# A change to a kernel

A Trainium2 kernel in raw Bass. Each change is traced through the code before it is run; then its result is given, and at the end why.

## The inputs

From the reference program:

~~~python
D_MODEL = 2048
BATCH = 1
SEQ = 256
DEPTH = 2
N_MIXERS = 2
N_HEADS = 16
HEAD_DIM = D_MODEL // N_HEADS
ATTN_WIDTH = N_HEADS * HEAD_DIM
MOBA_BLOCK = 256
MOBA_TOPK = 3
Q_CHUNK = 8
ROPE_THETA = 10000.0
CONV_WIDTH = D_MODEL
CONV_K = 31
RMS_EPS = 1e-6
LN_EPS = 1e-5
NEG = -1e30
N_ATTN_LAYERS = (DEPTH + 1) // 2
N_CONV_LAYERS = DEPTH // 2
kernel_name = "hybrid_moba_conformer_sandwich"
_drawn_inputs = setup_inputs
def setup_inputs(seed: int = 0) -> dict:
    key = jax.random.key(seed)
    ks = jax.random.split(key, 16)
    f32 = jnp.float32
    nrm = lambda k, shape, scale: jax.random.normal(k, shape, f32) * scale
    return {
        "x": nrm(ks[0], (BATCH, SEQ, D_MODEL), 1.0),
        "pre_norm_g": 1.0 + nrm(ks[1], (DEPTH, D_MODEL), 0.05),
        "post_norm_g": 1.0 + nrm(ks[2], (DEPTH, D_MODEL), 0.05),
        "attn_w_in": nrm(ks[3], (N_ATTN_LAYERS, D_MODEL, 4 * ATTN_WIDTH), D_MODEL ** -0.5),
        "attn_w_out": nrm(ks[4], (N_ATTN_LAYERS, ATTN_WIDTH, D_MODEL), ATTN_WIDTH ** -0.5),
        "conv_w_in": nrm(ks[5], (N_CONV_LAYERS, D_MODEL, 3 * CONV_WIDTH), D_MODEL ** -0.5),
        "conv_b_in": nrm(ks[6], (N_CONV_LAYERS, 2 * CONV_WIDTH), 0.02),
        "conv_w_dw": nrm(ks[7], (N_CONV_LAYERS, CONV_K, CONV_WIDTH), CONV_K ** -0.5),
        "conv_b_dw": nrm(ks[8], (N_CONV_LAYERS, CONV_WIDTH), 0.02),
        "conv_ln_g": 1.0 + nrm(ks[9], (N_CONV_LAYERS, CONV_WIDTH), 0.05),
        "conv_ln_b": nrm(ks[10], (N_CONV_LAYERS, CONV_WIDTH), 0.02),
        "conv_w_out": nrm(ks[11], (N_CONV_LAYERS, CONV_WIDTH, D_MODEL), CONV_WIDTH ** -0.5),
        "conv_b_out": nrm(ks[12], (N_CONV_LAYERS, D_MODEL), 0.02),
    }
def setup_inputs(seed=0):
    import zlib
    import numpy as np
    out = dict(_drawn_inputs(seed))
    spreads = {}
    factors = {'conv_b_in': 4.332, 'conv_ln_b': 4.847}
    for name, (base, spread) in spreads.items():
        noise = np.random.default_rng([zlib.crc32(name.encode()), seed]).standard_normal(out[name].shape)
        drawn = base * np.exp(spread * noise) if base else spread * noise
        out[name] = __import__('jax').numpy.asarray(drawn.astype(out[name].dtype))
    for name, factor in factors.items():
        out[name] = (out[name] * factor).astype(out[name].dtype)
    return out
~~~

## The kernel

This version passes the check below. Parts that the changes do not touch are left out, as marked.

~~~python
import numpy as np
from contextlib import ExitStack
import concourse.bass as bass
from concourse import mybir
P = 128
SEQ = 256
D = 2048
MT = SEQ // P
KT = D // P
NCOL = 512
SL_K = 2
SLICES = KT // SL_K
RING = 4
LOADS = 4
# ... lines 15 to 17 left out
TAPS = 31
PAD = TAPS - 1
UW = PAD + SEQ
SCALE = float(P) ** -0.5
RMS_EPS = 1e-6
LN_EPS = 1e-5
S_QKVZ = 0
S_OUT0 = S_QKVZ + 4 * NG * SLICES
S_AG = S_OUT0 + NG * SLICES
S_Z = S_AG + 2 * NG * SLICES
S_OUT1 = S_Z + NG * SLICES
# ... lines 29 to 41 stand in the diff
BLK = 32
BIASED_AT = {(0, 20): 1, (1, 14): 2, (2, 9): 3, (3, 5): 4, (4, 2): 5, (4, 26): 6, (5, 22): 7}
# ... lines 44 to 52 left out
OUT0_LAST = (19, 21, 23, 31)
OUT0_EVICT = (23, 25, 27)
# ... lines 55 to 62 stand in the diff
    ctx = ExitStack()
    with ctx:
        def sem(name):
            return ctx.enter_context(nc.semaphore(name))
        arena = ctx.enter_context(nc.sbuf_tensor("arena", [P, 207 * 256], f32))
        KB = 1024
        base = nc.sbuf_base - 207 * KB
        def at(name, offset, shape, dt=f32):
            size = 4
            for n in shape[1:]:
                size *= n
            if dt == mybir.dt.bfloat16:
                size //= 2
            assert offset + size <= 207 * KB, name
            return nc.alloc_sbuf_tensor_at(name, shape, dt, offset=base + offset)
        raw = at("raw", 0, [P, LOADS, 4, NCOL])
        w_hi = at("w_hi", 32 * KB, [P, RING, SL_K, NCOL], f32r)
        w_lo = at("w_lo", 48 * KB, [P, RING, SL_K, NCOL], f32r)
        xrow = at("xrow", 64 * KB, [P, MT, D])
        A = 80 * KB
        xT_hi = at("xT_hi", A, [P, KT, SEQ], f32r)
        xT_lo = at("xT_lo", A + 16 * KB, [P, KT, SEQ], f32r)
        gpost0 = at("gpost0", A, [P, D])
# ... lines 86 to 91 stand in the diff
        y1 = at("y1", B, [P, MT, D])
        zT = at("zT", B, [P, KT - G, SEQ])
        gpost1 = at("gpost1", A + 16 * KB, [P, D])
        bout = at("bout", A + 24 * KB, [P, D])
# ... lines 96 to 109 left out
        vT_hi = at("vT_hi", Dr, [P, KT, SEQ], f32r)
        vT_lo = at("vT_lo", Dr + 16 * KB, [P, KT, SEQ], f32r)
        C = 176 * KB
        v_row = at("v_row", C, [P, MT, NCOL])
        z_row = at("z_row", C + 4 * KB, [P, MT, NCOL])
        u_row = at("u_row", C + 8 * KB, [P, MT, NCOL])
        pT = at("pT", C + 12 * KB, [P, G, 3 * P])
# ... lines 117 to 125 stand in the diff
        sin_t = at("sin_t", C + 23 * KB + 512, [P, MT, P])
        ident = at("ident", C + 24 * KB + 512, [P, P])
        mask = at("mask", C + 25 * KB, [P, P])
        small = at("small", C + 25 * KB + 512, [P, 128])
        idle = at("idle", C + 26 * KB + 512, [P, P], mybir.dt.bfloat16)
# ... lines 131 to 146 left out
        acc = ctx.enter_context(nc.psum_tensor("acc", [P, 2, MT, NCOL], f32))
        X = [ctx.enter_context(nc.psum_tensor(f"X{i}", [P, NCOL], f32)) for i in range(4)]
        raw_ready = [sem(f"raw_ready{i}") for i in range(LOADS)]
        hi_ready = [sem(f"hi_ready{i}") for i in range(RING)]
# ... lines 151 to 154 left out
        first_used = [sem(f"first_used{i}") for i in range(RING)]
        rows_out = sem("rows_out")
# ... lines 157 to 175 stand in the diff
        xlo_ready = sem("xlo_ready")
        ssq_ready = sem("ssq_ready")
# ... lines 178 to 192 left out
        x1_ready = [sem("x1_ready0"), sem("x1_ready1")]
# ... lines 194 to 237 left out
        def hi_of(first, it, s):
            return w_first[s][0][:] if apart(first, it, s) else w_hi[:, s % RING]
        def lo_of(first, it, s):
# ... lines 241 to 250 stand in the diff
                return 16 * n + 16 * (n - S_AG // 2 // LOADS)
            return 16 * n + (16 * ((S_Z - S_AG) // 2 // LOADS) if first > S_AG else 0)
        @block.sync
        def _(sp):
            def load(first, it, per, j, w, col, k_group=None):
                u = first // 2 + j
                slot = u % LOADS
                if first or not isinstance(it, int) or it or j >= LOADS:
                    for i in (0, 1):
                        sp.wait_ge(lo_ready[(2 * u + i) % RING],
                                   rounds(first - 2 * LOADS, it, per, 2 * j + i))
                kg = j % 4 if k_group is None else k_group
                sp.dma_start(raw[:, slot], cols(w)[:, 4 * kg:4 * kg + 4, bass.ds(col, NCOL)]
# ... lines 264 to 299 stand in the diff
                for j in range(16):
                    load(S_QKVZ, g, 32, j, w_in0[0], g * NCOL + (j // 4) * D)
            for j in range(16):
                n, part = OUT0_ORDER[2 * j]
                load(S_OUT0, 0, 32, j, w_out0[0], n * NCOL, part // 2)
                if j == 3:
                    sp.wait_ge(w_used[RING - 1], rounds(S_OUT0, 0, 0, -1))
                    sp.dma_start(gpost0[:], post_g[0:1].to_broadcast([P, D])).then_inc(gpost0_in, 16)
            def pair_load(i, j):
                    u = S_AG // 2 + j
                    for r in (0, 1):
                        old = 2 * j + r - 2 * LOADS
                        if not isinstance(i, int):
                            sp.wait_ge(lo_ready[old % RING], rounds(S_AG, i, 16, old))
                        elif 0 <= old < RING:
                            sp.wait_ge(first_lo[old], 1)
                        else:
                            sp.wait_ge(lo_ready[old % RING], rounds(S_AG - 2 * LOADS, 0, 16, 2 * j + r))
# ... lines 318 to 323 left out
            for j in range(8):
                pair_load(0, j)
                if j == 6:
                    sp.wait_ge(w_used[RING - 1], rounds(S_OUT0, 0, 0, 4 * SLICES - 1))
                    sp.dma_start(brow[:], b_in[0:1].to_broadcast([P, 2 * D])).then_inc(bias_in, 16)
# ... lines 329 to 334 left out
            for j in range(16):
                n, part = OUT1_ORDER[2 * j]
                load(S_OUT1, 0, 32, j, w_out1[0], n * NCOL, part // 2)
                if j == 5:
                    sp.wait_ge(w_used[RING - 1], rounds(S_OUT1, 0, 0, -1))
                    sp.dma_start(gpost1[:], post_g[1:2].to_broadcast([P, D])).then_inc(bcast1_in, 16)
                    sp.dma_start(bout[:], b_out[0:1].to_broadcast([P, D])).then_inc(bcast1_in, 16)
            ov = out.rearrange("b (m p) n -> p (b m) n", p=P)
            n = 0
            for m in range(MT):
                for c in OUT_PARTS[m]:
                    n += 1
                    sp.wait_ge(o_ready, n)
                    sp.dma_start(ov[:, m, c], xrow[:, m, c]).then_inc(stored, 16)
            sp.wait_ge(stored, 16 * n)
        @block.tensor
        def _(pe):
            def row_products(first, s, m, hi, lo):
                par = ((first + s) // SLICES) % 2
                a, rows = acc[:, par, m], slice(m * P, (m + 1) * P)
# ... lines 355 to 361 left out
            def slice_products(first, it, per, s, hi, lo, place=None, banks=None):
                slot = s % RING
                block_no, part = place or (s // SLICES, s % SLICES)
                par = (first // SLICES + block_no) % 2
                pe.wait_ge(lo_ready[slot], rounds(first, it, per, s))
                order = [(i, m) for i in range(SL_K) for m in range(MT)]
                for n, (i, m) in enumerate(order):
                    k = SL_K * part + i
                    rows = slice(m * P, (m + 1) * P)
# ... lines 371 to 375 left out
                last.then_inc(w_used[slot], 1)
            def pair_T(rows, bank, tile):
                for i in range(2):
                    for m in range(MT):
                        last = nc.tensor.transpose(bank[:, i * SEQ + m * P:i * SEQ + (m + 1) * P],
                                                   rows[:, m, (tile + i) * P:(tile + i + 1) * P], ident[:])
                return last
            def row_T(h, m):
                pe.wait_ge(x1_ready[m], h + 1)
                for i in range(2):
                    last = nc.tensor.transpose(X[h % 4][:, i * SEQ + m * P:i * SEQ + (m + 1) * P],
                                               xrow[:, m, (2 * h + i) * P:(2 * h + i + 1) * P], ident[:])
                last.then_inc(xT_done, 1)
            def acc_free(b):
# ... lines 390 to 392 left out
                if 16 <= o < 20:
# ... lines 394 to 418 stand in the diff
                passes = [(xT_hi, w_hi, ((xhi_ready, n), (hi_ready[slot], rounds(S_QKVZ, 0, 0, h)))),
                          (xT_lo, w_hi, ((xlo_ready, n),)),
                          (xT_hi, w_lo, ((lo_ready[slot], rounds(S_QKVZ, 0, 0, h)),))]
                for p, (xs, ws, needs) in enumerate(passes):
                    for which, count in needs:
                        pe.wait_ge(which, count)
                    for i in range(SL_K):
                        k = SL_K * h + i
                        for m in range(MT):
                            last = nc.tensor.matmul(acc[:, 0, m], xs[:, k, m * P:(m + 1) * P],
                                                    ws[:, slot, i], start=(k == 0 and p == 0), stop=False)
                last.then_inc(w_used[slot], 1)
# ... lines 431 to 437 stand in the diff
                    for which, count in needs:
                        pe.wait_ge(which, count)
                    for m in range(MT):
                        last = nc.tensor.matmul(acc[:, 0, m], xs[:, t, m * P:(m + 1) * P], ws[:, slot, t % 2],
                                                start=(t == 0 and p == 0), stop=False)
# ... lines 443 to 475 stand in the diff
                nc.tensor.matmul(s[:, P:2 * P], qT[:, h, P:SEQ], kT[:, h, 0:P], start=True, stop=True)
# ... lines 477 to 489 left out
            def group(g, first):
                for s in range(SLICES if first else 0, 4 * SLICES):
                    if s % SLICES == 0 and not (first and s < 2 * SLICES):
                        pe.wait_ge(rows_out, 4 * g + s // SLICES - 1)
# ... lines 494 to 511 stand in the diff
                        for h in range(G):
# ... lines 513 to 532 left out
            last.then_inc(row0_done, 1)
# ... lines 534 to 539 stand in the diff
            acc_free(20)
            def first_rows(h, m):
                pe.wait_ge(first_lo[h], 1)
                pe.wait_ge(xlo_ready, units(h, m))
                last = row_products(S_AG, h, m, xT_hi, xT_lo)
# ... lines 545 to 555 left out
            row_T(2, 1)
# ... lines 557 to 570 stand in the diff
                    pe.wait_ge(upad_ready, h)
                pair_T(ag_row[:, buf], X[0], 0).then_inc(agT_done, 1)
# ... lines 573 to 631 left out
            def last_products(m):
                for s in range(4 * SLICES - RING, 4 * SLICES):
                    slot = s % RING
                    pe.wait_ge(lo_ready[slot], rounds(S_OUT1, 0, 0, s))
                    for i in range(SL_K):
                        k = SL_K * (s % SLICES) + i
                        rows = slice(m * P, (m + 1) * P)
# ... lines 639 to 647 left out
        def _(act):
            def high(first, it, per, s):
                u = first // 2 + s // 2
                slot = s % RING
# ... lines 652 to 660 left out
                if first or not isinstance(it, int) or it or s >= RING:
                    act.wait_ge(w_used[slot], rounds(first, it, per, s) - 1)
                nc.scalar.activation(w_hi[:, slot], raw[:, u % LOADS, 2 * half:2 * half + 2], ACT.Copy
                                     ).then_inc(hi_ready[slot], 1)
            def block_rows(first, it, per, s, dst, scale, func=ACT.Copy):
                act.wait_ge(w_used[RING - 1], rounds(first, it, per, s))
                par = ((first + s) // SLICES) % 2
                for m in range(MT):
# ... lines 669 to 675 stand in the diff
                    t = 2 * h + c
                    last = nc.scalar.activation(
# ... lines 678 to 712 stand in the diff
                    act.wait_ge(tile_in[t], 16)
                nc.scalar.activation(w_hi[:, h, c], raw[:, 0, t], ACT.Copy
                                     ).then_inc(hi_ready[h] if c else tile_whi, 1)
            for h in range(SLICES):
                if h < FINE:
# ... lines 718 to 732 stand in the diff
                for b in range(2):
                    last = nc.scalar.activation(uT_hi[:, bass.ds(g * 4 + 2 * b, 2)], uT[:, 2 * b:2 * b + 2], ACT.Copy)
# ... lines 735 to 742 left out
            def exponentials(g, h, first):
# ... lines 744 to 746 left out
                for m in range(MT):
                    c = slice(0, P) if m == 0 else slice(P, 3 * P)
                    last = nc.scalar.activation(probs[:, h, c], X[h][:, c], ACT.Exp, bias=neg_max[:, h, m:m + 1],
                                                scale=SCALE, accum_out=row_sum[:, h, m:m + 1])
                last.then_inc(p_ready, 1)
            def group(g, first):
                for s in range(SLICES + LEAD if first else 0, 4 * SLICES):
# ... lines 754 to 763 stand in the diff
                        block_rows(S_QKVZ, g, 32, 7, q_row, rms[0])
# ... lines 765 to 798 left out
            def row_squares(n, m):
                act.wait_ge(x1_ready[m], 2 * n + 2)
# ... lines 801 to 808 left out
            row_high(2, 1)
# ... lines 810 to 826 stand in the diff
                act.wait_ge(rows_out, 20 + e + 1)
# ... lines 828 to 831 left out
            def first_taps(e):
# ... lines 833 to 838 stand in the diff
                act.wait_ge(upad_ready, e + 1)
                if e >= 2:
                    act.wait_ge(conv_done, 2 * (e - 1))
                for c in range(2):
                    t = 2 * e + c
                    last = nc.scalar.activation(conv_bank(e)[:, c * SEQ:(c + 1) * SEQ], u_pad[:, t, 0:SEQ], ACT.Identity,
                                                scale=taps[:, t:t + 1], bias=vec[:, V_BDW + t:V_BDW + t + 1])
# ... lines 846 to 859 left out
            def final_high(n):
                act.wait_ge(t_ready, n + 1)
                nc.scalar.activation(vT_hi[:, 4 * n:4 * n + 4], cT[:, 4 * n:4 * n + 4], ACT.Copy).then_inc(vhi_ready, 1)
# ... lines 863 to 895 left out
        def _(dve):
            def low(first, it, per, s):
                u = first // 2 + s // 2
                slot = s % RING
# ... lines 900 to 902 left out
                else:
                    dve.wait_ge(hi_ready[slot], rounds(first, it, per, s))
                nc.vector.tensor_tensor(lo_of(first, it, s), raw[:, u % LOADS, 2 * half:2 * half + 2],
                                        hi_of(first, it, s).bitcast(f32), ALU.subtract
                                        ).then_inc(first_lo[s] if apart(first, it, s) else lo_ready[slot], 1)
            def row_low(h, m):
                dve.wait_ge(xhi_ready, units(h, m))
                for c in range(2):
                    t, rows = 2 * h + c, slice(m * P, (m + 1) * P)
                    last = nc.vector.scalar_tensor_tensor(
                        out=xT_lo[:, t, rows], in0=X[h % 4][:, c * SEQ + m * P:c * SEQ + (m + 1) * P],
# ... lines 914 to 927 stand in the diff
            def mean_of_parts(ready, count):
                dve.wait_ge(ssq_ready, ready)
                nc.vector.reduce_sum(mean_sum, ssq, AX.X).then_inc(sum_ready, 1)
                dve.wait_ge(sum_ready, count)
                mean_square(mean_sum)
# ... lines 933 to 946 stand in the diff
                dve.wait_ge(ready, n)
                nc.vector.tensor_tensor(w_lo[:, h, c], raw[:, 0, t], w_hi[:, h, c].bitcast(f32), ALU.subtract
                                        ).then_inc(lo_ready[h] if c else tile_wlo, 1)
            for h in range(SLICES):
                if h < FINE:
# ... lines 952 to 958 stand in the diff
            mean_of_parts(8, 1)
# ... lines 960 to 1015 left out
            def maxima(g, h):
# ... lines 1017 to 1022 left out
                nc.vector.reduce_max(row_max[:, h, 1:2], X[h][:, P:3 * P], AX.X).then_inc(max_ready, 1)
# ... lines 1024 to 1064 left out
            def mean_but_last(ready, count):
                dve.wait_ge(ssq_ready, ready)
                nc.vector.reduce_sum(mean_sum, ssq[:, :, 0:NG - 1], AX.X).then_inc(sum_ready, 1)
                dve.wait_ge(sum_ready, count)
                nc.vector.tensor_scalar(mean_part, mean_sum, 1.0 / D, RMS_EPS, ALU.mult, ALU.add
                                        ).then_inc(part_ready, 1)
            def mean_with_last(ready, part):
                dve.wait_ge(ssq_ready, ready)
                dve.wait_ge(part_ready, part)
                nc.vector.scalar_tensor_tensor(out=mean_sq, in0=ssq[:, :, NG - 1], scalar=1.0 / D, in1=mean_part,
                                               op0=ALU.mult, op1=ALU.add).then_inc(ms_ready, 1)
# ... lines 1076 to 1088 left out
            def row_residual(m, hs):
                for h in hs:
                    c = slice(h * SEQ, (h + 1) * SEQ)
                    nc.vector.scalar_tensor_tensor(
                        out=xrow[:, m, c], in0=y0[:, m, c], scalar=rms[1][:, m:m + 1], in1=xrow[:, m, c],
                        op0=ALU.mult, op1=ALU.add).then_inc(x1_ready[m], 1)
# ... lines 1095 to 1111 left out
            row_low(1, 1)
            row_residual(1, (6, 7))
# ... lines 1114 to 1120 stand in the diff
            nc.vector.memset(u_pad[:, :, 0:PAD], 0.0).then_inc(pad_set, 1)
            mean_of_parts(24, 3)
            dve.wait_ge(pad_set, 1)
            def rows_biased(e):
                dve.wait_ge(w_used[RING - 1], rounds(S_AG, 0, 16, SLICES * e + SLICES - 1))
# ... lines 1126 to 1131 stand in the diff
                for m in range(MT):
                    last = nc.vector.scalar_tensor_tensor(
                        out=ag_row[:, e % 2, m].rearrange("p (h c) -> p h c", h=2),
                        in0=acc[:, (S_AG // SLICES + e) % 2, m].rearrange("p (h c) -> p h c", h=2),
                        scalar=rms[2][:, m:m + 1], in1=b, op0=ALU.mult, op1=ALU.add)
                last.then_inc(rows_out, 1)
            def glu(e):
                dve.wait_ge(sig_ready, e + 1)
                a = ag_row[:, e % 2, :, 0:SEQ]
                nc.vector.tensor_tensor(a, a, sig[:, e % 2], ALU.mult).then_inc(glu_ready, 1)
            def conv_tap(h, c, k):
# ... lines 1143 to 1147 left out
                else:
                    dve.wait_ge(conv_step, h * 2 * (TAPS - 2) + 2 * (k - 2) + c + 1)
# ... lines 1150 to 1163 left out
            def row_stats(n):
                for m in range(MT):
                    if n == NG - 1:
                        dve.wait_ge(cR_done, MT * n + m + 1)
                        rows = X[3 - 3 * m][:]
                    else:
                        dve.wait_ge(c_ready, MT * n + m + 1)
                        rows = c_row[:, m, n * NCOL:(n + 1) * NCOL]
                    nc.vector.bn_stats(bn[:, m, n], rows).then_inc(bn_ready, 1)
# ... lines 1173 to 1187 left out
            def normalise(n):
# ... lines 1189 to 1192 left out
                nc.vector.tensor_tensor(c, c, wide[0], ALU.subtract).then_inc(centred, 1)
                dve.wait_ge(centred, n + 1)
                nc.vector.tensor_tensor(c, c, wide[1], ALU.mult).then_inc(norm_ready, 1)
# ... lines 1196 to 1207 left out
            def final_low(n):
                dve.wait_ge(vhi_ready, n + 1)
                nc.vector.tensor_tensor(vT_lo[:, 4 * n:4 * n + 4], cT[:, 4 * n:4 * n + 4],
                                        vT_hi[:, 4 * n:4 * n + 4].bitcast(f32), ALU.subtract).then_inc(vlo_ready, 1)
# ... lines 1212 to 1240 left out
            def out1_gained(n, m):
                dve.wait_ge(y_ready, MT * n + m + 1)
                c = slice(n * NCOL, (n + 1) * NCOL)
                nc.vector.tensor_tensor(yg1[:, m, c], y1[:, m, c], gpost1[:, c], ALU.mult).then_inc(yg_ready, 1)
# ... lines 1245 to 1255 left out
            def last_residual(m, c):
                nc.vector.scalar_tensor_tensor(
                    out=xrow[:, m, c], in0=yg1[:, m, c], scalar=rms[3][:, m:m + 1], in1=xrow[:, m, c],
                    op0=ALU.mult, op1=ALU.add).then_inc(o_ready, 1)
            def last_mean(ready, m):
                dve.wait_ge(ssq_ready, ready)
# ... lines 1262 to 1278 left out
        def _(pool):
# ... lines 1280 to 1282 left out
            def inverse_root(out_, in_, power, ready, count, done):
                pool.wait_ge(ready, count)
# ... lines 1285 to 1310 left out
            def low(first, it, per, s):
                u = first // 2 + s // 2
                slot = s % RING
                half = s % 2
                pool.wait_ge(hi_ready[slot], rounds(first, it, per, s))
                nc.gpsimd.tensor_tensor(w_lo[:, slot], raw[:, u % LOADS, 2 * half:2 * half + 2],
                                        w_hi[:, slot].bitcast(f32), ALU.subtract).then_inc(lo_ready[slot], 1)
# ... lines 1318 to 1336 left out
def kernel(x, pre_norm_g, post_norm_g, attn_w_in, attn_w_out, conv_w_in, conv_b_in, conv_w_dw, conv_b_dw,
           conv_ln_g, conv_ln_b, conv_w_out, conv_b_out):
    import concourse.bacc as bacc
    from concourse.bass_utils import run_bass_kernel_spmd
# ... lines 1341 to 1351 stand in the diff
    arrays, args = {}, {}
    for name, value in ins.items():
        a = np.ascontiguousarray(value)
        arrays[f"in_{name}"] = a
        args[name] = nc.dram_tensor(f"in_{name}", a.shape, mybir.dt.from_np(a.dtype), kind="ExternalInput").ap()
    args["out"] = nc.dram_tensor("out", (1, SEQ, D), mybir.dt.float32, kind="ExternalOutput").ap()
# ... lines 1358 to 1360 left out
~~~

## The check

Each version is built for the chip and then run in the instruction-level simulator with its race detector on. The run must end, and the outputs must be finite and agree with the reference within bounds. A version can fail by a data race, a semaphore race, a deadlock, NaN or inf, wrong values, a read of memory that it has not written, or a refusal by the build. The simulator fills memory that was never written with NaN and refuses most reads of bytes that still belong to an earlier tile. The race detector takes semaphore waits and drains, with what follows from them, as order. Queue order serves between TensorE's matmuls and transposes, except in the row-tile case below; on another engine it does not order a compute instruction's write after an earlier compute instruction's read, whatever the distance. It also counts as data races, when nothing orders them, two engines on one PSUM bank and 32-partition quadrant, reads included; two matmuls from different row tiles of one tiling mode into one bank and quadrant; and two Pool instructions in which different Q7 cores both read or both write the same 16 partitions, the cores being counted from each operand's start partition. A wait on an engine's compute instruction covers its earlier compute instructions. Most reads of SBUF or PSUM bytes last written under another tensor's name are refused, padding included.

## Change 1, to the kernel above

~~~diff
--- before.py
+++ after.py
@@ -29,13 +29,14 @@
 V_PRE0, V_PRE1, V_BA, V_BG, V_BDW, V_LNG, V_LNB = range(0, 7 * KT, KT)
 NPRE = 2 * KT
 NVEC = 5 * KT
+X_CHUNKS = ((0, 1), (1, 2), (2, 4), (4, 8), (8, KT))
 ROOT_AT = 27
 STAT_AT = 25
 ROWS_AT = (7, 9, 11, 23)
 LEAD = 2
 SPLIT_AFTER = ((), (), (2,), (3,), (4, 5), (6,), (7, 8), (9,))
 FINE = 2
-SQUARES_AFTER = (1, 2, 3, 5)
+SQUARES_AFTER = (4, 5, 6)
 STAGED = 4
 OUT_PARTS = ([slice(c, c + NCOL) for c in range(0, D, NCOL)],
              [slice(0, 768), slice(768, 1408), slice(1408, 1792), slice(1792, D)])
@@ -55,8 +56,7 @@
 TURN_Q, TURN_K = 15, 24
 SCORES_AT = 26
 TURN_P, VALUES_AT, GATE_ROWS_AT, TURN_U, SPLIT_U = 2, 4, 7, 8, 13
-DW_ROWS = TAPS * KT // 4
-def build(nc, x, pre_g, post_g, w_in0, w_out0, w_in1, b_in, w_dw, b_dw, ln_g, ln_b, w_out1, b_out,
+def build(nc, x, x_cols, vectors, tap_cols, post_g, w_in0, w_out0, w_in1, b_in, w_out1, b_out,
           rope_cos, rope_sin, identity, causal, out):
     f32, f32r = mybir.dt.float32, mybir.dt.float32r
     ALU, ACT, AX = mybir.AluOpType, mybir.ActivationFunctionType, mybir.AxisListType
@@ -86,6 +86,7 @@
         B = 112 * KB
         uT_hi = at("uT_hi", B, [P, KT, SEQ], f32r)
         uT_lo = at("uT_lo", B + 16 * KB, [P, KT, SEQ], f32r)
+        x_col = at("x_col", B, [P, KT, SEQ])
         c_row = at("c_row", B, [P, MT, D])
         brow = at("brow", B + 16 * KB, [P, 2 * D])
         z_row1 = at("z_row1", B + 16 * KB, [P, MT, D])
@@ -117,9 +118,6 @@
         cT = at("cT", C, [P, KT, SEQ])
         uT = at("uT", C + 27 * KB, [P, G, SEQ])
         junk1 = at("junk1", C + 16 * KB, [P, NCOL])
-        vec_rows = at("vec_rows", C, [NVEC, P])
-        dw_rows = at("dw_rows", C + 512, [DW_ROWS, 4, P])
-        pre_rows = at("pre_rows", C + 2 * KB + 512, [NPRE, P])
         vec = at("vec", C + 20 * KB, [P, NPRE + NVEC])
         taps = at("taps", C + 20 * KB + 512, [P, TAPS * KT])
         cos_t = at("cos_t", C + 22 * KB + 512, [P, MT, P])
@@ -157,19 +155,17 @@
         acc_read = sem("acc_read")
         tile_in = [sem(f"tile_in{i}") for i in range(2 * FINE - 1)]
         half_in = sem("half_in")
-        x_in = [sem(f"x_in{i}") for i in range(6)]
-        tile_xhi, tile_xlo = sem("tile_xhi"), sem("tile_xlo")
+        x_in = [sem(f"x_in{i}") for i in range(2)]
+        col_in = [sem(f"col_in{i}") for i in range(len(X_CHUNKS))]
+        tile_xhi = [sem("tile_xhi0"), sem("tile_xhi2")]
+        tile_xlo = sem("tile_xlo")
         tile_whi, tile_wlo = sem("tile_whi"), sem("tile_wlo")
-        tile_T = sem("tile_T")
         ident_in = sem("ident_in")
-        pre_in = sem("pre_in")
         vec_in = sem("vec_in")
-        dw_in = sem("dw_in")
+        taps_in = sem("taps_in")
         rope_in = sem("rope_in")
         gpost0_in = sem("gpost0_in")
         bcast1_in = sem("bcast1_in")
-        vec_T = sem("vec_T")
-        vec_ready = sem("vec_ready")
         const_set = sem("const_set")
         xT_done = sem("xT_done")
         xhi_ready = sem("xhi_ready")
@@ -241,10 +237,14 @@
             return w_first[s][1][:] if apart(first, it, s) else w_lo[:, s % RING]
         def units(h, m):
             return SLICES + (RING * m + h + 1 if h < RING else RING + h + 1)
-        def x_chunk(h):
-            return h if h < 4 else 2 + h // 2
+        def col_chunk(t):
+            return next(i for i, (_, end) in enumerate(X_CHUNKS) if t < end)
+        def units_T(h, m):
+            return units(h, m) - SLICES
         def of_tile(t, even, pair, count):
             return (even, t // 2 + 1) if t % 2 == 0 else (pair, count)
+        def of_tile_x(t, count):
+            return (tile_xhi[t // 2], 1) if t % 2 == 0 else (xhi_ready, count)
         def loaded(first, it, per, s):
             n = it * (per // 2 // LOADS) + (first + s) // 2 // LOADS + 1
             if first == S_AG:
@@ -264,36 +264,33 @@
                              ).then_inc(raw_ready[slot], 16)
             xv = x.rearrange("b (m p) n -> p (b m) n", p=P)
             wv = cols(w_in0[0])
-            def x_load(first, last):
-                c = slice(first * SEQ, (last + 1) * SEQ)
-                sp.dma_start(xrow[:, :, c], xv[:, :, c]).then_inc(x_in[x_chunk(first)], 16)
+            def x_load(i):
+                c = slice(i * D // 2, (i + 1) * D // 2)
+                sp.dma_start(xrow[:, :, c], xv[:, :, c]).then_inc(x_in[i], 16)
             def w_load(n, first, last, done):
                 k = 2 * SL_K * n
                 sp.dma_start(raw[:, n, first:last + 1], wv[:, k + first:k + last + 1, 0:NCOL]).then_inc(done, 16)
-            sp.dma_start(ident[:], identity).then_inc(ident_in, 16)
-            x_load(0, 0)
+            def col_load(i):
+                a, b = X_CHUNKS[i]
+                sp.dma_start(x_col[:, a:b], x_cols[:, a:b]).then_inc(col_in[i], 16)
             w_load(0, 0, 0, tile_in[0])
             w_load(0, 1, 1, tile_in[1])
-            x_load(1, 1)
             w_load(0, 2, 2, tile_in[2])
             w_load(0, 3, 3, raw_ready[0])
-            x_load(2, 2)
+            col_load(3)
             w_load(1, 0, 1, half_in)
-            x_load(3, 3)
             w_load(1, 2, 3, raw_ready[1])
-            x_load(4, 5)
+            col_load(4)
             load(S_QKVZ, 0, 32, 2, w_in0[0], 0)
-            x_load(6, 7)
             load(S_QKVZ, 0, 32, 3, w_in0[0], 0)
+            x_load(0)
+            x_load(1)
             load(S_QKVZ, 0, 32, 4, w_in0[0], D)
-            for v, rows, src in ((V_BA, 2 * KT, b_in), (V_BDW, KT, b_dw), (V_LNG, KT, ln_g), (V_LNB, KT, ln_b)):
-                sp.dma_start(vec_rows[v - NPRE:v - NPRE + rows, :], src.rearrange("l (t c) -> (l t) c", c=P)
-                             ).then_inc(vec_in, 16)
             sp.dma_start(cos_t[:], rope_cos).then_inc(rope_in, 16)
             sp.dma_start(sin_t[:], rope_sin).then_inc(rope_in, 16)
             sp.dma_start(mask[:], causal).then_inc(rope_in, 16)
-            sp.dma_start(dw_rows[:], w_dw[0].rearrange("k (t c) -> (k t) c", c=P)
-                         .rearrange("(q r) c -> r q c", r=DW_ROWS)).then_inc(dw_in, 16)
+            sp.dma_start(ident[:], identity).then_inc(ident_in, 16)
+            sp.dma_start(taps[:], tap_cols).then_inc(taps_in, 16)
             for j in range(5, 16):
                 load(S_QKVZ, 0, 32, j, w_in0[0], (j // 4) * D)
             with sp.Fori(1, NG) as g:
@@ -394,25 +391,11 @@
                     pe.wait_ge(acc_read, o - 15)
                 if o >= 32:
                     pe.wait_ge(y_ready, MT * (o - 31))
-            def input_T(layer, h):
-                if layer == 0:
-                    pe.wait_ge(x_in[x_chunk(h)], 16)
-                    if h == 1:
-                        pe.wait_ge(vec_ready, 1)
-                    if h >= 4:
-                        pe.wait_ge(xlo_ready, h - 3)
-                else:
-                    for m in range(MT):
-                        pe.wait_ge(x1_ready[m], h + 1)
-                    pe.wait_ge(xlo_ready, units(h - 4, 1))
-                if layer == 0 and h < FINE:
-                    for t in (2 * h, 2 * h + 1):
-                        for m in range(MT):
-                            last = nc.tensor.transpose(X[t][:, m * P:(m + 1) * P], xrow[:, m, t * P:(t + 1) * P],
-                                                       ident[:])
-                        last.then_inc(xT_done if t % 2 else tile_T, 1)
-                else:
-                    pair_T(xrow, X[h % 4], 2 * h).then_inc(xT_done, 1)
+            def input_T(h):
+                for m in range(MT):
+                    pe.wait_ge(x1_ready[m], h + 1)
+                pe.wait_ge(xlo_ready, units(h - 4, 1))
+                pair_T(xrow, X[h % 4], 2 * h).then_inc(xT_done, 1)
             def staged_products(h):
                 slot = h % RING
                 n = h + 1
@@ -431,7 +414,7 @@
             def tile_products(t):
                 slot = t // 2
                 n = t // 2 + 1
-                passes = [(xT_hi, w_hi, (of_tile(t, tile_xhi, xhi_ready, n), of_tile(t, tile_whi, hi_ready[slot], 1))),
+                passes = [(xT_hi, w_hi, (of_tile_x(t, n), of_tile(t, tile_whi, hi_ready[slot], 1))),
                           (xT_lo, w_hi, (of_tile(t, tile_xlo, xlo_ready, n),)),
                           (xT_hi, w_lo, (of_tile(t, tile_wlo, lo_ready[slot], 1),))]
                 for p, (xs, ws, needs) in enumerate(passes):
@@ -443,33 +426,20 @@
                 if t % 2:
                     last.then_inc(w_used[slot], 1)
             def first_block():
-                tile_products(0)
-                input_T(0, 1)
-                tile_products(1)
-                tile_products(2)
-                input_T(0, 2)
-                tile_products(3)
-                input_T(0, 3)
+                for t in range(2 * FINE):
+                    tile_products(t)
                 for h in range(FINE, SLICES):
                     if h < STAGED:
                         staged_products(h)
                     else:
                         pe.wait_ge(xlo_ready, h + 1)
                         slice_products(S_QKVZ, 0, 32, h, xT_hi, xT_lo)
-                    if h + 2 < SLICES:
-                        input_T(0, h + 2)
             def keep_clock(n):
                 for _ in range(n):
                     nc.tensor.matmul(acc[:, 0, 0], idle[:], idle[:].rearrange("p (o c) -> p o c", o=1)
                                      .to_broadcast([P, NCOL // P, P]), start=True, stop=True)
             pe.wait_ge(const_set, 1)
-            keep_clock(4)
-            pe.wait_ge(ident_in, 16)
-            pe.wait_ge(pre_in, 16)
-            nc.tensor.transpose(X[3][:, 0:NPRE], pre_rows[:], ident[0:NPRE, 0:NPRE]).then_inc(vec_T, 1)
-            keep_clock(3)
-            input_T(0, 0)
-            keep_clock(2)
+            keep_clock(8)
             first_block()
             def scores(g, h):
                 s = X[h]
@@ -494,18 +464,8 @@
                     slice_products(S_QKVZ, g, 32, s, xT_hi, xT_lo)
                     if s == VALUES_AT and not first:
                         values(g - 1)
-                    if s == 9 and first:
-                        pe.wait_ge(vec_in, 16 * 4)
-                        nc.tensor.transpose(X[1][:, 0:NVEC], vec_rows[:], ident[0:NVEC, 0:NVEC])
-                        pe.wait_ge(dw_in, 16)
-                        for q in range(4):
-                            last = nc.tensor.transpose(X[0][:, q * DW_ROWS:(q + 1) * DW_ROWS], dw_rows[:, q, :],
-                                                       ident[0:DW_ROWS, 0:DW_ROWS])
-                        last.then_inc(vec_T, 1)
                     if s == SCORES_AT:
-                        if first:
-                            pe.wait_ge(vec_ready, 2)
-                        else:
+                        if not first:
                             pe.wait_ge(u_ready, g)
                         pe.wait_ge(qT_ready, 4 * (g + 1))
                         pe.wait_ge(kT_ready, 4 * (g + 1))
@@ -534,6 +494,7 @@
             for s in last_slices:
                 if s == last_slices[-1]:
                     pe.wait_ge(ulo_ready, NG)
+                    pe.wait_ge(ident_in, 16)
                     row_T(0, 0)
                     row_T(1, 0)
                 row_products(S_OUT0, s, 1, uT_hi, uT_lo).then_inc(w_used[s % RING], 1)
@@ -557,14 +518,14 @@
             first_rows(1, 1)
             row_T(3, 1)
             first_rows(2, 1)
-            input_T(1, 4)
+            input_T(4)
             first_rows(3, 1)
-            input_T(1, 5)
+            input_T(5)
             for h in range(RING, SLICES):
                 pe.wait_ge(xlo_ready, units(h, 1))
                 slice_products(S_AG, 0, 16, h, xT_hi, xT_lo)
                 if h + 2 < SLICES:
-                    input_T(1, h + 2)
+                    input_T(h + 2)
             def conv_input_pair(h, buf, first):
                 pe.wait_ge(glu_ready, h + 1)
                 if not first:
@@ -669,7 +630,7 @@
                     last = nc.scalar.activation(dst[:, m], acc[:, par, m], func, scale=scale[:, m:m + 1])
                 last.then_inc(rows_out, 1)
             def row_high(h, m):
-                act.wait_ge(xT_done, units(h, m))
+                act.wait_ge(xT_done, units_T(h, m))
                 if h == RING - 1:
                     act.wait_ge(acc_read, NG)
                 for c in range(2):
@@ -678,35 +639,40 @@
                         xT_hi[:, t, m * P:(m + 1) * P], X[h % 4][:, c * SEQ + m * P:c * SEQ + (m + 1) * P], ACT.Copy,
                         scale=vec[:, V_PRE1 + t:V_PRE1 + t + 1])
                 last.then_inc(xhi_ready, 1)
-            def input_high(layer, n, vcol):
-                act.wait_ge(xT_done, units(n, 1) if layer else n + 1)
+            def input_high(n):
+                act.wait_ge(xT_done, units_T(n, 1))
                 for c in range(2):
                     t = 2 * n + c
                     last = nc.scalar.activation(
                         xT_hi[:, t], X[n % 4][:, c * SEQ:(c + 1) * SEQ], ACT.Copy,
-                        scale=vec[:, vcol + t:vcol + t + 1])
+                        scale=vec[:, V_PRE1 + t:V_PRE1 + t + 1])
+                last.then_inc(xhi_ready, 1)
+            def column_high(h):
+                act.wait_ge(col_in[col_chunk(2 * h)], 16)
+                for t in (2 * h, 2 * h + 1):
+                    last = nc.scalar.activation(xT_hi[:, t], x_col[:, t], ACT.Copy,
+                                                scale=vec[:, V_PRE0 + t:V_PRE0 + t + 1])
                 last.then_inc(xhi_ready, 1)
             def squares(junk, row, m, n, before):
                 if before:
                     act.wait_ge(ssq_ready, before)
                 nc.scalar.activation(junk, row, ACT.Square, accum_out=ssq[:, m, n:n + 1]).then_inc(ssq_ready, 1)
-            act.dma_start(pre_rows[:], pre_g.rearrange("l (t c) -> (l t) c", c=P)).then_inc(pre_in, 16)
-            act.wait_ge(vec_T, 1)
-            nc.scalar.activation(vec[:, 0:NPRE], X[3][:, 0:NPRE], ACT.Copy).then_inc(vec_ready, 1)
-            act.wait_ge(vec_ready, 1)
+            def col_load(i):
+                a, b = X_CHUNKS[i]
+                act.dma_start(x_col[:, a:b], x_cols[:, a:b]).then_inc(col_in[i], 16)
+            col_load(0)
+            act.dma_start(vec[:], vectors).then_inc(vec_in, 16)
+            col_load(1)
+            col_load(2)
+            act.wait_ge(vec_in, 16)
             def input_squares(junk, n, m, before):
                 squares(junk, xrow[:, m, n * NCOL:(n + 1) * NCOL], m, n, before)
-            def wait_columns(n):
-                for i in sorted({x_chunk(2 * n), x_chunk(2 * n + 1)}):
-                    act.wait_ge(x_in[i], 16)
             def tile_high(t):
                 h, c = t // 2, t % 2
                 if t:
-                    ready, n = of_tile(t, tile_T, xT_done, h + 1)
-                    act.wait_ge(ready, n)
-                    nc.scalar.activation(xT_hi[:, t], X[t][:, 0:SEQ], ACT.Copy,
-                                         scale=vec[:, V_PRE0 + t:V_PRE0 + t + 1]
-                                         ).then_inc(xhi_ready if c else tile_xhi, 1)
+                    act.wait_ge(col_in[col_chunk(t)], 16)
+                    nc.scalar.activation(xT_hi[:, t], x_col[:, t], ACT.Copy, scale=vec[:, V_PRE0 + t:V_PRE0 + t + 1]
+                                         ).then_inc(xhi_ready if c else tile_xhi[h], 1)
                 if t == 2 * FINE - 1:
                     act.wait_ge(raw_ready[0], 16)
                 else:
@@ -718,15 +684,15 @@
                     tile_high(2 * h)
                     tile_high(2 * h + 1)
                 else:
-                    input_high(0, h, V_PRE0)
+                    column_high(h)
                 for s in SPLIT_AFTER[h]:
                     high(S_QKVZ, 0, 32, s)
                 if h in SQUARES_AFTER:
                     n = SQUARES_AFTER.index(h)
-                    wait_columns(n // 2)
+                    act.wait_ge(x_in[n // 4], 16)
                     input_squares(junk0[:], n // 2, n % 2, n)
             for n in range(len(SQUARES_AFTER), SLICES):
-                wait_columns(n // 2)
+                act.wait_ge(x_in[n // 4], 16)
                 input_squares(junk0[:], n // 2, n % 2, n)
             def heads_high(g):
                 act.wait_ge(uT_ready, 4 * (g + 1))
@@ -754,10 +720,6 @@
                     high(S_QKVZ, g, 32, s)
                     if not first:
                         group_end(s, g - 1)
-                    if s == 12 and first:
-                        act.wait_ge(vec_T, 2)
-                        nc.scalar.activation(vec[:, NPRE:NPRE + NVEC], X[1][:, 0:NVEC], ACT.Copy)
-                        nc.scalar.activation(taps[:], X[0][:, 0:TAPS * KT], ACT.Copy).then_inc(vec_ready, 1)
                     if s == 11:
                         if first:
                             act.wait_ge(rms_ready, 1)
@@ -810,17 +772,17 @@
             high(S_AG, 0, 16, RING)
             row_high(3, 1)
             high(S_AG, 0, 16, RING + 1)
-            input_high(1, 4, V_PRE1)
+            input_high(4)
             row_squares(3, 0)
             high(S_AG, 0, 16, RING + 2)
-            input_high(1, 5, V_PRE1)
+            input_high(5)
             row_squares(0, 1)
             high(S_AG, 0, 16, RING + 3)
             row_squares(1, 1)
-            input_high(1, 6, V_PRE1)
+            input_high(6)
             high(S_AG, 0, 16, SLICES)
             row_squares(2, 1)
-            input_high(1, 7, V_PRE1)
+            input_high(7)
             high(S_AG, 0, 16, SLICES + 1)
             row_squares(3, 1)
             def sigmoids(e):
@@ -833,6 +795,7 @@
                 act.wait_ge(agT_done, e + 1)
                 if e == 0:
                     act.wait_ge(pad_set, 1)
+                    act.wait_ge(taps_in, 16)
                 for c in range(2):
                     last = nc.scalar.activation(u_pad[:, 2 * e + c, PAD:UW], X[0][:, c * SEQ:(c + 1) * SEQ], ACT.Copy)
                 last.then_inc(upad_ready, 1)
@@ -914,14 +877,21 @@
                         scalar=vec[:, V_PRE1 + t:V_PRE1 + t + 1], in1=xT_hi[:, t, rows].bitcast(f32),
                         op0=ALU.mult, op1=ALU.subtract)
                 last.then_inc(xlo_ready, 1)
-            def input_low(layer, n, vcol):
-                dve.wait_ge(xhi_ready, units(n, 1) if layer else n + 1)
+            def input_low(n):
+                dve.wait_ge(xhi_ready, units(n, 1))
                 for c in range(2):
                     t = 2 * n + c
                     last = nc.vector.scalar_tensor_tensor(
                         out=xT_lo[:, t], in0=X[n % 4][:, c * SEQ:(c + 1) * SEQ],
-                        scalar=vec[:, vcol + t:vcol + t + 1], in1=xT_hi[:, t].bitcast(f32),
+                        scalar=vec[:, V_PRE1 + t:V_PRE1 + t + 1], in1=xT_hi[:, t].bitcast(f32),
                         op0=ALU.mult, op1=ALU.subtract)
+                last.then_inc(xlo_ready, 1)
+            def column_low(h):
+                dve.wait_ge(xhi_ready, h + 1)
+                for t in (2 * h, 2 * h + 1):
+                    last = nc.vector.scalar_tensor_tensor(
+                        out=xT_lo[:, t], in0=x_col[:, t], scalar=vec[:, V_PRE0 + t:V_PRE0 + t + 1],
+                        in1=xT_hi[:, t].bitcast(f32), op0=ALU.mult, op1=ALU.subtract)
                 last.then_inc(xlo_ready, 1)
             def mean_square(first):
                 nc.vector.tensor_scalar(mean_sq, first, 1.0 / D, RMS_EPS, ALU.mult, ALU.add).then_inc(ms_ready, 1)
@@ -933,14 +903,14 @@
             def tile_low(t):
                 h, c = t // 2, t % 2
                 if t == 0:
-                    dve.wait_ge(vec_ready, 1)
-                    dve.wait_ge(tile_T, 1)
-                    nc.vector.tensor_scalar(xT_hi[:, 0], X[0][:, 0:SEQ], vec[:, V_PRE0:V_PRE0 + 1], None, ALU.mult
-                                            ).then_inc(tile_xhi, 1)
-                ready, n = of_tile(t, tile_xhi, xhi_ready, h + 1)
+                    dve.wait_ge(vec_in, 16)
+                    dve.wait_ge(col_in[0], 16)
+                    nc.vector.tensor_scalar(xT_hi[:, 0], x_col[:, 0], vec[:, V_PRE0:V_PRE0 + 1], None, ALU.mult
+                                            ).then_inc(tile_xhi[0], 1)
+                ready, n = of_tile_x(t, h + 1)
                 dve.wait_ge(ready, n)
                 nc.vector.scalar_tensor_tensor(
-                    out=xT_lo[:, t], in0=X[t][:, 0:SEQ], scalar=vec[:, V_PRE0 + t:V_PRE0 + t + 1],
+                    out=xT_lo[:, t], in0=x_col[:, t], scalar=vec[:, V_PRE0 + t:V_PRE0 + t + 1],
                     in1=xT_hi[:, t].bitcast(f32), op0=ALU.mult, op1=ALU.subtract
                     ).then_inc(xlo_ready if c else tile_xlo, 1)
                 ready, n = of_tile(t, tile_whi, hi_ready[h], 1)
@@ -952,7 +922,8 @@
                     tile_low(2 * h)
                     tile_low(2 * h + 1)
                 else:
-                    input_low(0, h, V_PRE0)
+                    dve.wait_ge(col_in[col_chunk(2 * h)], 16)
+                    column_low(h)
                 for s in SPLIT_AFTER[h]:
                     low(S_QKVZ, 0, 32, s)
             dve.wait_ge(rope_in, 48)
@@ -1114,7 +1085,7 @@
             row_low(2, 1)
             row_low(3, 1)
             for h in range(RING, SLICES):
-                input_low(1, h, V_PRE1)
+                input_low(h)
             for m in range(MT):
                 dve.wait_ge(x1_ready[m], SLICES)
             dve.wait_ge(first_used[RING - 1], 1)
@@ -1126,6 +1097,7 @@
                 if e == 0:
                     dve.wait_ge(rms_ready, 4)
                     dve.wait_ge(bias_in, 16)
+                    dve.wait_ge(taps_in, 16)
                 if e >= 2:
                     dve.wait_ge(agT_done, e - 1)
                 b = brow[:].rearrange("p (h c) -> p h c", h=2)[:, :, e * SEQ:(e + 1) * SEQ]
@@ -1341,11 +1313,15 @@
     inv_freq = (1.0 / (_ROPE_THETA ** (np.arange(HALF, dtype=np.float32) * 2.0 / P))).astype(np.float32)
     ang = np.arange(SEQ, dtype=np.float32)[:, None] * inv_freq[None, :]
     cos, sin = np.cos(ang), np.sin(ang)
+    by_column = lambda a: np.asarray(a).reshape(-1, KT, P).transpose(2, 1, 0)
     by_row = lambda a: np.ascontiguousarray(a.reshape(MT, P, P).transpose(1, 0, 2), np.float32)
     ins = dict(
-        x=x, pre_g=pre_norm_g, post_g=post_norm_g, w_in0=attn_w_in, w_out0=attn_w_out, w_in1=conv_w_in,
-        b_in=conv_b_in, w_dw=conv_w_dw, b_dw=conv_b_dw, ln_g=conv_ln_g, ln_b=conv_ln_b, w_out1=conv_w_out,
-        b_out=conv_b_out,
+        x=x, x_cols=by_column(x[0]), tap_cols=by_column(conv_w_dw[0]).transpose(0, 2, 1).reshape(P, TAPS * KT),
+        vectors=np.concatenate([by_column(v)[:, :, i] for v, i in (
+            (pre_norm_g, 0), (pre_norm_g, 1), (conv_b_in.reshape(2, D), 0), (conv_b_in.reshape(2, D), 1),
+            (conv_b_dw, 0), (conv_ln_g, 0), (conv_ln_b, 0))], axis=1),
+        post_g=post_norm_g, w_in0=attn_w_in, w_out0=attn_w_out, w_in1=conv_w_in, b_in=conv_b_in,
+        w_out1=conv_w_out, b_out=conv_b_out,
         rope_cos=by_row(np.concatenate([cos, cos], 1)), rope_sin=by_row(np.concatenate([-sin, sin], 1)),
         identity=np.eye(P, dtype=np.float32), causal=np.triu(np.full((P, P), -1e30, np.float32), 1))
     nc = bacc.Bacc("TRN2", target_bir_lowering=False, num_devices=1)
~~~

### Trace

1. The diff, hunk by hunk.
   - Constants: `X_CHUNKS` is new and `SQUARES_AFTER` becomes (4,5,6).
   - `build` takes `x_cols`, `vectors` and `tap_cols`. `DW_ROWS` goes.
   - SBUF: `x_col` is added at B. `vec_rows`, `dw_rows` and `pre_rows` go.
   - Semaphores: 2 `x_in`, 5 `col_in`, a two-element `tile_xhi`, and `taps_in`. `tile_T`, `pre_in`, `dw_in`, `vec_T` and `vec_ready` go.
   - Helpers: `col_chunk`, `units_T`, `of_tile_x`.
   - SP: x loads become two halves; `ident` moves late; `taps` comes directly.
   - PE: layer-0 transposes and vector transposes go; the `ident_in` wait moves to the last output slice.
   - ACT and DVE: layer 0 reads `x_col` instead of X banks. ACT loads `vec` and three x chunks.
   - Host: arrays are laid out by column.

2. Host layouts. `by_column(x[0])` reshapes (256,2048) to (256,16,128) and transposes to (128,16,256), so [p,t,s] = x[s, 128t+p], which fits `x_col` [P,KT,SEQ]. `vectors` joins seven [128,16] blocks in the order pre0, pre1, BA, BG, BDW, LNG, LNB, matching the `V_*` offsets 0,16,...,96; the width is 112 = NPRE+NVEC. `tap_cols` goes (128,16,31), then (128,31,16), then 496 columns, so column 16k+t. The old path put `(k t)` row 124q+r in column q*124+r, the same index, and the k=0 use `taps[:, t:t+1]` agrees. The `ins` keys match the new parameter names one for one.

3. Space and chunks. `x_col` takes 16*256*4 = 16 KiB, ending where `uT_lo` starts. `col_chunk` gives 0, 1, 2, 2 for t=0..3, 3 for 4..7, and 4 for 8..15. ACT issues chunks 0 to 2 and SP issues 3 and 4, each once, on its own semaphore. Every column is written under the name `x_col`.

4. Does each first reader of `x_col` wait? DVE t=0 waits `col_in[0]` and `vec_in`. ACT t=1 waits `col_in[1]`; t=2 and t=3 wait `col_in[2]`. DVE `tile_low` waits for ACT's `xhi_ready` 1 at t=1, `tile_xhi[1]` at t=2 and `xhi_ready` 2 at t=3, all raised after ACT's own chunk wait. For h=2, ACT waits chunk 3; for h=7, chunk 4; DVE waits the same chunk and `xhi_ready` h+1. ACT waits `vec_in` before any scale operand. All readers are covered.

5. Counts for layer 0. `xhi_ready` rises at t=1 and t=3, then once in `column_high` for h=2..7, total 8. `xlo_ready` does the same on DVE. The old single `tile_xhi` would now have increments from DVE and ACT with no order between them; the split list gives each one increment, and `of_tile_x` picks index t//2 with count 1. `tile_xlo` still has only DVE increments, at t=0 and t=2. No wait can be met by the wrong increment here.

6. `xT_done` lost its 8 layer-0 increments. In layer 1, `units_T(0,0)` = 8+1-8 = 1, `units_T(3,1)` = 8 and `units_T(7,1)` = 12. Eight `row_T` calls and four `input_T` calls make 12. DVE still uses `units` on `xhi_ready`, which keeps its 8 from layer 0. `input_T(4)` waits `xlo_ready` `units(0,1)` = 13, which is the release of X[0]. These agree.

7. Does writing `uT_hi` over `x_col` race with the old reads? `heads_high` on ACT writes after `uT_ready`. ACT's reads raise `xhi_ready`, DVE waits for 8 of them, DVE's reads raise `xlo_ready`, and PE waits for it in `slice_products` of the first block. Attention values that feed `uT` come after those products. Queue order alone would not order ACT's write after its own read, but this semaphore chain does.

8. The moved `ident`. The start of PE no longer waits `ident_in`; the next wait is before `row_T(0, 0)`. Is `ident` read in between, at TURN_Q = 15 or the other turns? Those lines are left out.
   - In the earlier code, X[0] and X[1] held vector transposes from s=9, and the wait for ACT's reads, `pe.wait_ge(vec_ready, 2)`, stood only at SCORES_AT = 26. A PE turn into X at 15 or 24 would have needed it earlier.
   - At s=15 block 0 is being evicted from parity 0 and block 1 is still accumulating in parity 1, so `acc` has no free place for it.
   - `uT` is an SBUF tensor that ACT splits, the count is 4 per group, and `BLK = 32` exists. That fits 32×32 block transposes on VectorE, whose output, the Trainium skill says, is SBUF.
   
   So the printed evidence points to no PE use of `ident` in the groups. From `row_T` on, the wait precedes every printed transpose.

9. Waits lost with removed blocks. PE's `vec_ready` 2 guarded X[0] and X[1] against ACT reads; no layer-0 X write or read remains, so scores is now the first X user. The old `x_in` waits on PE also covered DVE's read of `xrow` in `row_residual`. Now ACT waits both `x_in` before its squares, and DVE's `mean_of_parts(8, 1)` waits `ssq_ready` 8, so that read is still ordered.

10. Squares. n=0,1,2 run after h=4,5,6 and n=3..7 after the loop. `x_in[n // 4]`: n=0..3 read 512-column blocks 0 and 1, inside the first half; n=4..7 read blocks 2 and 3, the second half. The total is 8 and `before` is n. The place of `junk0` is left out; nothing printed puts it in B.

11. `taps`. ACT waits `taps_in` at `e == 0` before raising `upad_ready`, and DVE waits it in `rows_biased(0)`, ahead of the convolution. A Pool reader would follow through those semaphores. The DMA writes C+20.5 KiB to C+22 KiB+448, clear of `vec` and `cos_t`. LN and bias columns of `vec` come with the one DMA that both engines waited on.

12. Deadlock. SP issues all x chunks, both x halves and weight loads 0..3 before its first wait at j=4. That wait needs DVE splits 0 and 1, whose inputs are already issued. ACT's wait at h=4 for `x_in[0]` is met by an issued DMA. `ident` and `taps` follow j=4 and gate only later work. No cycle appears.

13. Legality. DVE reads fp32 SBUF inputs and a [P,1] scalar, all from partition 0. The DMAs are plain fp32 on SP and ACT, with a contiguous last dimension. `act.dma_start` was already in use. The semaphore count falls by two.

14. Weighing. No certain fault was found. The riskiest change is the late `ident`, closed for the printed readers by `pe.wait_ge(ident_in, 16)` before `row_T(0, 0)`; the residual risk is a PE turn in unseen lines, or a buffer in B in use early. The reuse of B is closed by the chain `xlo_ready` to `uT_ready`. The forecast is a pass.

Verdict before the run: it passes the check (chance of passing: 86 in 100).

### Result

The version passed the check. It also gave the right result on a Trainium2 chip.

## Why change 1 passed

A near version failed with a semaphore race:

~~~text
SemaphoreRace: Activation (I-3459) increments semaphore 141:tile_xhi from 1 to 2 and is not ordered after DVE (I-4543)'s wait for it >= 1, which can be met by DVE (I-4541) (incremented it to 1) and also by this update: on hardware the wait may pass after either.
~~~

From that version to this one:

~~~diff
--- before.py
+++ after.py
@@ -158,5 +158,6 @@
         x_in = [sem(f"x_in{i}") for i in range(2)]
         col_in = [sem(f"col_in{i}") for i in range(len(X_CHUNKS))]
-        tile_xhi, tile_xlo = sem("tile_xhi"), sem("tile_xlo")
+        tile_xhi = [sem("tile_xhi0"), sem("tile_xhi2")]
+        tile_xlo = sem("tile_xlo")
         tile_whi, tile_wlo = sem("tile_whi"), sem("tile_wlo")
         ident_in = sem("ident_in")
@@ -243,4 +244,6 @@
         def of_tile(t, even, pair, count):
             return (even, t // 2 + 1) if t % 2 == 0 else (pair, count)
+        def of_tile_x(t, count):
+            return (tile_xhi[t // 2], 1) if t % 2 == 0 else (xhi_ready, count)
         def loaded(first, it, per, s):
             n = it * (per // 2 // LOADS) + (first + s) // 2 // LOADS + 1
@@ -412,5 +415,5 @@
                 slot = t // 2
                 n = t // 2 + 1
-                passes = [(xT_hi, w_hi, (of_tile(t, tile_xhi, xhi_ready, n), of_tile(t, tile_whi, hi_ready[slot], 1))),
+                passes = [(xT_hi, w_hi, (of_tile_x(t, n), of_tile(t, tile_whi, hi_ready[slot], 1))),
                           (xT_lo, w_hi, (of_tile(t, tile_xlo, xlo_ready, n),)),
                           (xT_hi, w_lo, (of_tile(t, tile_wlo, lo_ready[slot], 1),))]
@@ -670,5 +673,5 @@
                     act.wait_ge(col_in[col_chunk(t)], 16)
                     nc.scalar.activation(xT_hi[:, t], x_col[:, t], ACT.Copy, scale=vec[:, V_PRE0 + t:V_PRE0 + t + 1]
-                                         ).then_inc(xhi_ready if c else tile_xhi, 1)
+                                         ).then_inc(xhi_ready if c else tile_xhi[h], 1)
                 if t == 2 * FINE - 1:
                     act.wait_ge(raw_ready[0], 16)
@@ -904,6 +907,6 @@
                     dve.wait_ge(col_in[0], 16)
                     nc.vector.tensor_scalar(xT_hi[:, 0], x_col[:, 0], vec[:, V_PRE0:V_PRE0 + 1], None, ALU.mult
-                                            ).then_inc(tile_xhi, 1)
-                ready, n = of_tile(t, tile_xhi, xhi_ready, h + 1)
+                                            ).then_inc(tile_xhi[0], 1)
+                ready, n = of_tile_x(t, h + 1)
                 dve.wait_ge(ready, n)
                 nc.vector.scalar_tensor_tensor(
~~~

The easiest place to break was the hand-over of the early even tiles. DVE makes `xT_hi[:, 0]` and ACT makes `xT_hi[:, 2]`; both once raised one `tile_xhi`. In the kernel before the change that held: ACT's tile 2 waited on `tile_T` 2, which PE raised in `input_T(0, 1)`, issued after `tile_products(0)`. That call waits for `tile_xlo`, which DVE raises after its own `tile_xhi` wait. The change removes those transposes, so ACT's tile 2 waits only on `col_in[2]` and ACT's own inputs, none of which follows DVE's wait or the increment it counts.

The near version kept the shared semaphore. Its message has Activation (I-3459) taking it from 1 to 2, unordered after DVE (I-4543)'s wait for 1, which DVE (I-4541) was meant to meet; these are likely tile 2's activation and tile 0's `scalar_tensor_tensor` and `tensor_scalar`. The rule, from the message, is that a wait must not be meetable by a different increment that is ordered neither after the wait nor after the increments it counts.

The passing version gives each tile its own semaphore: `tile_xhi[h]` on ACT, `tile_xhi[0]` on DVE, and `(tile_xhi[t // 2], 1)` for the waiters on DVE and PE. Each has one increment. `xhi_ready` stays with ACT here and `tile_xlo` with DVE.

The trace in hindsight. The forecast was right, and step 5 decided it: it foresaw the near version's race and the split that closes it. Step 12 is false in "SP issues all x chunks": SP issues chunks 3 and 4, ACT issues 0 to 2. ACT does so before its first wait, so no deadlock follows. Step 8 is false in "A PE turn into X at 15 or 24 would have needed it earlier": the s=9 transposes held X[0] and X[1], so a turn into X[2] or X[3] needed no such wait. Its point that `acc` has no free place is unsupported too: a turn of `q_row` at s=15 would follow block 0's eviction, and PE's products do not write parity 0 again until s=16. Its conclusion about `ident` was a guess from left-out lines, as was step 9's "scores is now the first X user". Step 10 left the place of `junk0` open, and step 7 assumed the unseen source of `uT_ready`. Step 7 also places the `xlo_ready` wait in `slice_products`; the printed wait stands just before that call, in `first_block`. The pass reports no fault from any of these doubts.

To carry over. When a change removes a stage that sat between two engines, check each semaphore both engines increment: the removed waits may have been the only order between one engine's increment and another's wait or increment.
